# A change to a kernel

A Trainium2 kernel in Tile. Each change is traced through the code before it is run; then its result is given, and at the end why.

## The inputs

From the reference program:

~~~python
D_MODEL = 1024
BATCH = 1
SEQ = 256
DEPTH = 2
HEAD_DIM = 64
CONV_CH = 512
CONV_K = 3
FOX_HEADS = 8
FOX_WIDTH = FOX_HEADS * HEAD_DIM
EVEN_IN = 3 * CONV_CH + 3 * FOX_WIDTH + FOX_HEADS
Q_BLOCK = 128
NSA_GROUPS = 4
NSA_HPG = 4
NSA_HEADS = NSA_GROUPS * NSA_HPG
NSA_WIDTH = NSA_HEADS * HEAD_DIM
NSA_KV = NSA_GROUPS * HEAD_DIM
CMP_LEN = 32
CMP_STRIDE = 16
SLC_LEN = 64
SLC_TOPN = 16
WINDOW = 512
SLC_QCHUNK = 16
ODD_IN = NSA_WIDTH + 6 * NSA_KV + 3 * NSA_HEADS
REL_BUCKETS = 32
REL_MAX_DIST = 128
PEER_HEADS = 8
PEER_NKEYS = 128
PEER_EXPERTS = PEER_NKEYS * PEER_NKEYS
PEER_QDIM = 128
PEER_TOPK = 16
PEER_CHUNK = 128
N_EVEN = (DEPTH + 1) // 2
N_ODD = DEPTH // 2
EPS = 1e-6
NEG_INF = -1e30
FORCE_SCORE = 1e6
SSD_HEADS = 16
SSD_HEAD_DIM = 64
SSD_WIDTH = SSD_HEADS * SSD_HEAD_DIM
SSD_GROUPS = 4
SSD_STATE = 128
CONV_K_2 = 4
SSD_CHUNK = 128
CONV_DIM = SSD_WIDTH + 2 * SSD_GROUPS * SSD_STATE
ATT_HEADS = 16
ATT_HEAD_DIM = 64
ATT_WIDTH = ATT_HEADS * ATT_HEAD_DIM
def setup_inputs(seed=0):
    out = dict(first_inputs(seed))
    for name, value in second_inputs(seed + 1).items():
        if name != "x":
            out[name + "_2"] = value
    return out
def setup_inputs(seed=0):
    import zlib
    import numpy as np
    out = dict(_drawn_inputs(seed))
    spreads = {}
    factors = {'even_q_g': 7.801,
     'even_k_g': 7.219,
     'odd_b_gate': 8.0,
     'odd_q_g': 8.0,
     'odd_k_g': 8.0,
     'odd_cmp_pos': 3.285,
     'ffn1_norm_2': 4.248,
     'd_skip_2': 110.36,
     'ssd_norm_2': 14.15,
     'q_norm_2': 23.1,
     'k_norm_2': 101.307,
     'ffn2_norm_2': 6.113,
     'conv_b_2': 3.493,
     'dt_bias_2': 2.946,
     'a_log_2': 3.393}
    for name, (base, spread) in spreads.items():
        noise = np.random.default_rng([zlib.crc32(name.encode()), seed]).standard_normal(out[name].shape)
        drawn = base * np.exp(spread * noise) if base else spread * noise
        out[name] = jnp.asarray(drawn.astype(out[name].dtype))
    for name, factor in factors.items():
        out[name] = (out[name] * factor).astype(out[name].dtype)
    return out
~~~

## The kernel

This version passes the check below. Parts that the changes do not touch are left out, as marked.

~~~python
from contextlib import ExitStack
from itertools import chain
import numpy as np
import concourse.bacc as bacc
import concourse.bass as bass
import concourse.tile as tile
from concourse import mybir
from concourse.bass_utils import run_bass_kernel_spmd
F32 = mybir.dt.float32
F32R = mybir.dt.float32r
BF = mybir.dt.bfloat16
F16 = mybir.dt.float16
# ... lines 13 to 15 left out
OP = mybir.AluOpType
AX = mybir.AxisListType
PSUM = bass.MemoryType.PSUM
DRAM = bass.MemoryType.DRAM
T = 256
# ... lines 21 to 23 left out
NEG = -1e30
# ... lines 25 to 35 left out
CONST = {}
def _consts():
    at = 0
    for name, n in (("ident", 128), ("esel", 62), ("tval", 2), ("gsel", 7)):
        CONST[name] = (at, n)
        at += n
    return at
N_CONST = _consts()
class Net:
    def __init__(self, tc, io, ctx):
        self.tc, self.nc, self.io = tc, tc.nc, io
        self.keep = ctx.enter_context(tc.tile_pool(name="keep", bufs=1, reuse_waits="tile"))
        self.bufs = {}
        self.buffers(ctx, w_raw=2, w_hi=3, w_lo=3)
        self.nrm = ctx.enter_context(tc.tile_pool(name="norm", bufs=1, reuse_waits="tile"))
        self.first = ExitStack()
        self.dram = ctx.enter_context(tc.tile_pool(name="dram", bufs=1, space=DRAM))
        self.tmp = self.first.enter_context(tc.tile_pool(name="tmp", bufs=1, reuse_waits="tile"))
        self.nlo = 0
        self.pattern = "VVP"
        self.side = "right"
        self.ahead = None
        self.enter = None
        nc = self.nc
        k = self.keep
        self.silc = self.tmp.tile([128, D], F32, name="silc")
        cv = io["cvec"]
        nc.scalar.dma_start(self.silc, bass.AP(tensor=cv.tensor, offset=cv.offset, ap=[[0, 128], [1, D]]))
# ... lines 64 to 70 stand in the diff
        nc.vector.memset(self.eps, EPS)
        self.mods = k.tile([128, 96], F32, name="mods")
        self.mcol = k.tile([128, 32], F32, name="mcol")
        self.ones = k.tile([128, 1], F32, name="ones")
        nc.vector.memset(self.ones, 1.0)
        self.xh = k.tile([128, NB, T], F32R, name="xh")
        self.xl = k.tile([128, NB, T], F32R, name="xl")
        self.ident = self.c("ident")
        self.identr = k.tile([16, 16], F32R, name="identr")
        nc.vector.tensor_copy(self.identr, self.ident[:16, :16])
        self.esel = self.c("esel")
        self.gsel = self.c("gsel")
    def c(self, name):
        a, n = CONST[name]
        return self.cst[:, a:a + n]
    def s(self, name, i=None, n=1, p=128):
        a, w = SMALL[name]
        if i is None:
            return self.sm[:p, a:a + w]
        return self.sm[:p, a + i:a + i + n]
    def other(self):
        return "left" if self.side == "right" else "right"
    def buffers(self, ctx, **more):
        for name, n in more.items():
            pool = ctx.enter_context(self.tc.tile_pool(name=f"{name}{len(self.bufs)}", bufs=n, reuse_waits="tile"))
            self.bufs[name] = self.bufs.get(name, []) + [pool] * n
    def buffer(self, name, shape, dtype):
        pools = self.bufs[name]
# ... lines 99 to 111 left out
    def split(self, src, n=D):
        hi = self.buffer("w_hi", [128, D], F32R)
        lo = self.buffer("w_lo", [128, D], F32R)
        self.nc.scalar.activation(hi[:, :n], src, AF.Copy)
        self.sub(lo[:, :n], src, hi[:, :n].bitcast(F32))
        return hi, lo
    def units(self, ap):
# ... lines 119 to 122 left out
    def prefetch(self, ap):
        u = self.units(ap)
# ... lines 125 to 127 left out
    def stage_units(self, ap):
        u, self.ahead = self.ahead or self.units(ap), None
        return u
    def mm3(self, ps, wh, wl, xh, xl, start, stop):
        mm = self.nc.tensor.matmul
        mm(ps, wh, xh, start=start, stop=False, skip_group_check=True)
        mm(ps, wh, xl, start=False, stop=False, skip_group_check=True)
        mm(ps, wl, xh, start=False, stop=stop, skip_group_check=True)
# ... lines 136 to 143 left out
    def gemm_rows(self, pss, units, x=None):
        xh, xl = x or (self.xh, self.xl)
        for u in range(4):
            hi, lo = next(units)
            for cc in range(2):
                c = 2 * u + cc
                sl = slice(cc * 512, cc * 512 + 512)
                for tt in range(2):
                    ts = slice(tt * 128, tt * 128 + 128)
                    self.mm3r(pss[tt], xh[:, c, ts], xl[:, c, ts], hi[:, sl], lo[:, sl], c == 0, c == NB - 1)
    def mm3r(self, ps, xh, xl, wh, wl, start, stop):
        mm = self.nc.tensor.matmul
        mm(ps, xh, wh, start=start, stop=False, skip_group_check=True)
        mm(ps, xh, wl, start=False, stop=False, skip_group_check=True)
        mm(ps, xl, wh, start=False, stop=stop, skip_group_check=True)
# ... lines 159 to 176 left out
    def norm_start(self, a, ps):
        nc = self.nc
        if a is not None:
            self.sum = self.nrm.tile([128, T], F32, name="sum", bufs=2)
        def square(c):
            sq = self.sum if a is not None and c == 0 else self.nrm.tile([128, T], F32, name="sq", bufs=4)
            nc.scalar.activation(sq, self.x[:, c], AF.Square)
            if a is None:
                nc.tensor.matmul(ps, self.ones.to_broadcast([128, 128]), sq, start=c == 0, stop=c == NB - 1)
                if c == NB - 1:
                    self.r = self.rstd(self.nrm, ps, [128, T], D)
            elif c:
                nc.gpsimd.tensor_tensor(self.sum, self.sum, sq, op=OP.add)
        def block(c):
            if a is None:
                return square(c)
            nc.scalar.activation(self.xh[:, c], self.x[:, c], AF.Copy, scale=a(c))
# ... lines 194 to 199 left out
    def rms(self, ps):
        self.nc.tensor.matmul(ps, self.ones.to_broadcast([128, 128]), self.sum, start=True, stop=True)
        return self.rstd(self.nrm, ps, [128, T], D)
    def norm(self, a, b, blocks=range(NB)):
        nc = self.nc
        for c in blocks:
            t = self.nrm.tile([128, T], F32, name="sq", bufs=4)
# ... lines 207 to 210 left out
    def head_stat(self, tmp, ps, src, b, nb, w, start=None, stop=None):
        sq = self.nrm.tile([128, T], F32, name="sq", bufs=4)
        self.nc.scalar.activation(sq[:, :w], src, AF.Square)
        self.nc.tensor.matmul(ps, self.esel[:, 30 - 2 * b:30 - 2 * b + 2 * nb], sq[:, :w],
# ... lines 215 to 233 left out
    def ada_block(self, u, pool, bufs):
        nc = self.nc
        t = pool.tile([128, D], F32, name="ada", bufs=bufs)
        nc.sync.dma_start(t, self.io["ada"][u])
        nc.vector.scalar_tensor_tensor(t, t, 1.0, self.silc, op0=OP.mult, op1=OP.mult,
                                       accum_out=self.mods[:, u:u + 1])
    def ada(self, n):
        for _ in range(min(n, 96 - self.ada_at)):
            self.ada_block(self.ada_at, self.tmp, 2)
            self.ada_at += 1
# ... lines 244 to 267 left out
    def attend(self, W, ps, mult, vrow, pv, o):
# ... lines 269 to 283 left out
        pt = self.tp.tile([128, 512], F32, name="tp")
# ... lines 285 to 288 left out
        nc.scalar.activation(pts, pt[:, :384], AF.Copy)
        mm = nc.tensor.matmul
        mm(pv[o:o + 64, :], vrow[0], pts[:, 0:256], start=True, stop=False, skip_group_check=True)
        mm(pv[o:o + 64, 128:256], vrow[1], pts[:, 256:384], start=False, stop=True, skip_group_check=True)
    def parts(self, yh, yl, src):
        self.nc.scalar.activation(yh, src, AF.Copy)
        self.nc.vector.tensor_tensor(yl, src, yh.bitcast(F32), op=OP.subtract)
def even_mixer(E):
    nc, tc, io = E.nc, E.tc, E.io
    with ExitStack() as ctx:
        S = ctx.enter_context(tc.tile_pool(name="ev", bufs=1, reuse_waits="tile"))
        W = ctx.enter_context(tc.tile_pool(name="evw", bufs=2, reuse_waits="tile"))
        yh = S.tile([128, NB, T], F32R, name="yh")
        yl = S.tile([128, NB, T], F32R, name="yl")
        qk = S.tile([128, 8, T], F32, name="qk")
        units = E.stage_units(io["even_in"])
        with ExitStack() as ctx2:
            E.pattern = "P"
            A = ctx2.enter_context(tc.tile_pool(name="ada1", bufs=6, reuse_waits="tile"))
            acc = E.accs(ctx2.enter_context(tc.tile_pool(name="acc", bufs=1, space=PSUM, reuse_waits="tile")))
            if E.ada_at == 0:
                for c in range(NB):
                    E.ada_block(NB + c, A, 6)
                    E.ada_block(c, A, 6)
                    E.norm(*E.ada_norm(0, 0, c, 1), [c])
                    E.accum(acc, next(units), E.xh[:, c], E.xl[:, c], c == 0, c == NB - 1)
                E.ada_at = 2 * NB
            for u in range(8):
                nc.scalar.activation(qk[:, u], acc[u // 2][:, u % 2], AF.Copy)
        with ExitStack() as ctx2:
            at = ctx2.enter_context(tc.tile_pool(name="at", bufs=2, space=PSUM, reuse_waits="tile"))
            pvp = ctx2.enter_context(tc.tile_pool(name="pv", bufs=1, space=PSUM, reuse_waits="tile"))
            E.tp = ctx2.enter_context(tc.tile_pool(name="tp", bufs=1, space=PSUM, reuse_waits="tile"))
# ... lines 322 to 343 stand in the diff
            bf = E.s("b_f", 0, p=8)
            z = S.tile([8, T], F32, name="z")
            e = S.tile([8, T], F32, name="e")
            e1 = S.tile([8, T], F32, name="e1")
            l = S.tile([8, T], F32, name="l")
            one = S.tile([8, T], F32, name="one")
            nc.vector.memset(one, 1.0)
            nc.scalar.activation(z, ps[:8], AF.Abs, bias=bf)
            nc.scalar.activation(e, z, AF.Exp, scale=-1.0)
            nc.vector.tensor_scalar(z, ps[:8], bf, 0.0, op0=OP.add, op1=OP.min)
            log1p(E, l, e, e1)
            nc.vector.tensor_tensor(z, l, z, op=OP.subtract)
            cum = S.tile([8, 384], F32, name="cum")
            nc.vector.tensor_tensor_scan(cum[:, 128:], one, z, 0.0, op0=OP.mult, op1=OP.add)
            nc.vector.tensor_copy(cum[:, :128], cum[:, 128:256])
            for u in range(8):
                ps = at.tile([128, T], F32, name="at")
# ... lines 361 to 372 stand in the diff
                for hf in range(2):
                    h, o = 2 * blk + hf, 64 * hf
                    ps = at.tile([128, 384], F32, name="at")
                    m = nc.tensor.matmul
                    m(ps, E.ident[:8, h:h + 1].to_broadcast([8, 128]), cum, start=True, stop=False,
                      skip_group_check=True)
                    m(ps, identb, maskb, start=False, stop=False, skip_group_check=True)
                    m(ps[:, 0:128], qk[o:o + 64, blk, 0:128], qk[o:o + 64, 4 + blk, 0:128], start=False, stop=False,
                      skip_group_check=True)
                    m(ps[:, 128:384], qk[o:o + 64, blk, 128:256], qk[o:o + 64, 4 + blk], start=False, stop=True,
# ... lines 383 to 388 stand in the diff
                    E.gemm(ps, next(units))
                    if k and blk < 4:
                        E.ada(1)
                    if k == 0:
                        cc = W.tile([128, T], F32, name="cc")
                        nc.scalar.activation(cc, ps, AF.Copy)
                    elif k == 1:
                        u = W.tile([128, T], F32, name="u")
                        nc.vector.tensor_tensor(u, ps, cc, op=OP.mult)
                        cv = W.tile([128, T], F32, name="cv")
                        wcol = lambda j: E.s("conv_w", blk * 3 + j)
                        nc.vector.tensor_scalar(cv, u, wcol(2), None, op0=OP.mult)
                        for j in (1, 0):
                            d = 2 - j
                            nc.vector.scalar_tensor_tensor(cv[:, d:], u[:, :T - d], wcol(j), cv[:, d:], op0=OP.mult,
                                                           op1=OP.add)
                    else:
                        nc.vector.tensor_tensor(cv, ps, cv, op=OP.mult)
                        E.parts(yh[:, blk], yl[:, blk], cv)
        with tc.tile_pool(name="acc", bufs=1, space=PSUM, reuse_waits="tile") as ap:
            acc = E.accs(ap)
            units = E.units(io["even_out"])
            for k in range(8):
                E.accum(acc, next(units), yh[:, k], yl[:, k], k == 0, k == 7)
            E.pattern = "VVP"
            E.ada_add(16, 8)
            E.residual(acc, lambda n: E.mods[:, 16 + n:17 + n], ap, "norm_ps")
def log1p(E, out, e, t):
    nc = E.nc
    nc.vector.tensor_scalar(t, e, 1.0, None, op0=OP.add)
    nc.scalar.activation(out, t, AF.Ln)
    nc.vector.scalar_tensor_tensor(e, t, 1.0, e, op0=OP.subtract, op1=OP.subtract)
    nc.vector.reciprocal(t, t)
    nc.vector.tensor_tensor(e, e, t, op=OP.mult)
    nc.vector.tensor_tensor(out, out, e, op=OP.subtract)
def ffn(E, i, half):
    nc, tc, io = E.nc, E.tc, E.io
    with ExitStack() as ctx:
        W = ctx.enter_context(tc.tile_pool(name="ffw", bufs=2, reuse_waits="tile"))
        acc = E.accs(ctx.enter_context(tc.tile_pool(name="acc", bufs=1, space=PSUM, side=E.side, reuse_waits="tile")))
        mm = ctx.enter_context(tc.tile_pool(name="mm", bufs=4, space=PSUM, side=E.other(), reuse_waits="tile"))
        units = E.stage_units(io[f"ffn{half}_{i}"])
        NF = 22
        def drain(k, hh, hl):
            E.accum(acc, next(units), hh, hl, k == 0, k == NF - 1)
# ... lines 434 to 446 left out
        for k in range(NF):
            pg = mm.tile([128, T], F32, name="mm")
            pu = mm.tile([128, T], F32, name="mm")
            if k == 0:
                E.gemms([pg, pu], [next(units), next(units)])
# ... lines 452 to 454 left out
            E.gemm(pg, next(units))
            if k == 1:
                E.gemm(pu, next(units))
# ... lines 458 to 460 left out
            if k > 1:
                E.gemm(pu, next(units))
# ... lines 463 to 467 left out
def peer(E, l):
    nc, tc, io = E.nc, E.tc, E.io
# ... lines 470 to 472 left out
    with ExitStack() as ctx:
        K = ctx.enter_context(tc.tile_pool(name="pk", bufs=1, reuse_waits="tile"))
        mm = ctx.enter_context(tc.tile_pool(name="mm", bufs=2, space=PSUM, reuse_waits="tile"))
        g2 = ctx.enter_context(tc.tile_pool(name="g2", bufs=2, space=PSUM, reuse_waits="tile"))
        acc = E.accs(ctx.enter_context(tc.tile_pool(name="acc", bufs=1, space=PSUM, reuse_waits="tile")))
        ring = K.tile([128, NR * NK, T], F32, name="ring")
        iota = K.tile([128, 128], BF, name="iota")
        ui = E.units(io["peer_u"][l])
        back = iter(())
        def up(k):
            for j in range(NK):
                next(back, None)
                ps = mm.tile([128, T], F32, name="mm")
                E.gemm(ps, next(ui))
                nc.scalar.activation(ring[:, k % NR * NK + j], ps, AF.Gelu_apprx_tanh)
        vi = E.units(io["peer_v"][l])
        V = ctx.enter_context(tc.tile_pool(name="wv", bufs=2, reuse_waits="tile"))
        def down(k, ada=False):
            for j in range(0, NK, 2):
                if ada:
                    E.ada(1)
                wh = V.tile([128, 2, T], F32R, name="wh")
                wl = V.tile([128, 2, T], F32R, name="wl")
                at = k % NR * NK + j
                E.parts(wh, wl, ring[:, at:at + 2])
                for jj in range(2):
                    n = k * NK + j + jj
                    next(back, None)
# ... lines 501 to 509 stand in the diff
            sv = Q.tile([128, 2, 8, 2, 16], F32, name="sv")
            si = Q.tile([128, 2, 8, 2, 16], U32, name="si")
            cv = Q.tile([128, 2, 8, 16], F32, name="cv")
            ci = Q.tile([128, 2, 8, 16], U32, name="ci")
            def top(vals, idx, src, n):
                s2 = W.tile([128, 128], F32, name="s2", bufs=1)[:, :n]
                nc.vector.max(vals[:, 0:8], src)
                nc.vector.max_index(idx[:, 0:8], vals[:, 0:8], src)
                nc.vector.match_replace(s2, vals[:, 0:8], src, -3e38)
                nc.vector.max(vals[:, 8:16], s2)
                nc.vector.max_index(idx[:, 8:16], vals[:, 8:16], s2)
            wq = E.stage_units(io["peer_wq"][l])
            firsts = [mm.tile([128, T], F32, name="mm"), mm.tile([128, T], F32, name="mm"),
                      g2.tile([128, T], F32, name="g2")]
            E.gemms(firsts, [next(wq) for _ in range(3)])
            for h in range(8):
                if h < 3:
                    ps = firsts[h]
                else:
                    ps = mm.tile([128, T], F32, name="mm")
                    E.gemm(ps, next(wq))
                q = E.nrm.tile([128, T], F32, name="sq", bufs=4)
                nc.scalar.activation(q, ps, AF.Copy)
                for p in range(2):
                    sp = g2.tile([128, 2, 128], F32, name="g2")
                    for tt in range(2):
                        nc.tensor.matmul(sp[:, tt], q[p * 64:p * 64 + 64, tt * 128:tt * 128 + 128],
                                         keys[p * 64:p * 64 + 64], start=tt == 0, stop=True, skip_group_check=True)
                    nc.scalar.activation(s[:, :, h, p], sp, AF.Copy)
                for tt in range(2):
                    for p in range(2):
                        top(sv[:, tt, h, p], si[:, tt, h, p], s[:, tt, h, p], 128)
# ... lines 542 to 551 left out
            for tt in range(2):
                for h in range(8):
                    top(cv[:, tt, h], ci[:, tt, h], cand[:, tt * 8 + h], 50)
# ... lines 555 to 561 left out
            c = E.nrm.tile([128, T], F32, name="sq", bufs=4).bitcast(BF)[:, :256]
# ... lines 563 to 579 left out
            for p in range(2):
                for tt in range(2):
                    eq = W.tile([128, 128, 16], BF, name="eq", bufs=1)
                    nc.vector.tensor_tensor(eq, ra[:, p, tt * 128:tt * 128 + 128, None].to_broadcast([128, 128, 16]),
                                            iota[:, None, 0:16].to_broadcast([128, 128, 16]), op=OP.is_equal)
                    eqh = eq.rearrange("p (h k) a -> p h k a", h=8)
                    nc.vector.tensor_tensor(eqh, eqh, sib[:, tt, :, p, None, :].to_broadcast([128, 8, 16, 16]),
# ... lines 587 to 589 left out
                    nc.vector.tensor_tensor(ij[:, p, tt], eq[:, :, 0], eq[:, :, 1], op=OP.add)
            ijt = E.nrm.tile([128, 2, T], BF, name="rs_v256")
            g12 = E.nrm.tile([128, 2, T], F16, name="rs_r256")
# ... lines 593 to 596 left out
            for tt in range(2):
                sl = slice(tt * 128, tt * 128 + 128)
                nc.tensor.transpose(tr[:, 0, sl], ij[:, 0, tt], E.ident)
                nc.tensor.transpose(tr[:, 1, sl], ij[:, 1, tt], E.ident)
                nc.tensor.transpose(tr2[:, 0, sl], exv[:, tt], E.ident)
# ... lines 602 to 610 left out
        def weigh(j0, nj):
            for t0 in range(0, T, 512 // nj):
                nt = min(512 // nj, T - t0)
                sh = [128, nt, nj]
                o = [E.nrm.tile([128, 512], F16, name=n, bufs=b)[:, :nt * nj].rearrange("p (t j) -> p t j", j=nj)
                     for n, b in (("sum", 2), ("sq", 4), ("sq", 4))]
                nc.vector.tensor_tensor(o[0], JT[:, t0:t0 + nt, None].to_broadcast(sh),
                                        iota[:, None, j0:j0 + nj].to_broadcast(sh), op=OP.is_equal)
# ... lines 619 to 630 left out
        for t0 in range(0, T, TB):
            nc.vector.tensor_tensor(OI[:, t0:t0 + TB], IT[:, t0:t0 + TB, None].to_broadcast([128, TB, 128]),
                                    iota[:, None, :].to_broadcast([128, TB, 128]), op=OP.is_equal, saturate=False)
        for _ in weigh(0, 32):
            pass
        up(2)
        E.pattern = "VP"
        up(3)
        up(4)
        back = weigh(32, 48)
        E.pattern = "PPV"
        down(0)
        up(5)
        down(1)
        for _ in back:
            pass
        E.pattern = "VP"
        up(6)
        down(2, True)
        up(7)
        E.pattern = "P"
        back = weigh(80, 48)
        down(3)
        down(4)
        for _ in back:
            pass
        E.pattern = "VP"
        for k in range(5, 8):
            down(k, k < 7)
        E.ada(96)
        E.pattern = "VVP"
        u0 = l * 48 + 40
        E.ada_add(u0, 8)
        E.residual(acc, lambda n: E.mods[:, u0 + n:u0 + n + 1], g2, "g2")
def relative_lines(E, pool):
    nc, io = E.nc, E.io
    mm_ = nc.tensor.matmul
# ... lines 668 to 677 stand in the diff
        nc.vector.tensor_tensor(rest, tab, tb[:, 0], op=OP.subtract)
        nc.vector.tensor_copy(tb[:, 1], rest)
        nc.vector.tensor_tensor(rest, rest, tb[:, 1], op=OP.subtract)
        nc.vector.tensor_copy(tb[:, 2], rest)
        ps = pool.tile([128, 512], F32, name="tp")
        for k in range(3):
            mm_(ps[:16, :384], tb[:, k], oh[:, :384], start=k == 0, stop=k == 2)
        line = B.tile([16, 384], F32, name="line")
        nc.vector.tensor_copy(line, ps[:16, :384])
        E.lines = E.dram.tile([16, 384], F32, name="lines")
        nc.gpsimd.dma_start(E.lines, line)
        ps = pool.tile([128, 2, 16, 16], F32, name="tp")
        for ti in range(2):
            for n in range(16):
                o = 384 + ti * 128 - 16 * n + 240
                for k in range(3):
                    mm_(ps[:, ti, n], oh[:, o:o + 128], tb[:, k], start=ti + n + k == 0, stop=k == 2,
                        skip_group_check=True)
        biasc = B.tile([128, 2, 16, 16], F32, name="biasc")
        nc.vector.tensor_copy(biasc.rearrange("p t h n -> p t n h"), ps)
        E.biasc = E.dram.tile([128, 512], F32, name="biasc_d")
        nc.gpsimd.dma_start(E.biasc, biasc.rearrange("p t h n -> p (t h n)"))
def odd_mixer(E):
    nc, tc, io = E.nc, E.tc, E.io
    mm_ = nc.tensor.matmul
    with ExitStack() as ctx:
        S = ctx.enter_context(tc.tile_pool(name="od", bufs=1, reuse_waits="tile"))
        W = ctx.enter_context(tc.tile_pool(name="odw", bufs=3, reuse_waits="tile"))
# ... lines 706 to 710 left out
        pvp = ctx.enter_context(tc.tile_pool(name="pv", bufs=1, space=PSUM, reuse_waits="tile"))
        tp = ctx.enter_context(tc.tile_pool(name="tp", bufs=1, space=PSUM, reuse_waits="tile"))
# ... lines 713 to 727 left out
        units = E.stage_units(io["odd_in"])
        ctx3 = ctx.enter_context(ExitStack())
        if True:
            mm = ctx3.enter_context(tc.tile_pool(name="mm", bufs=3, space=PSUM, reuse_waits="tile"))
            st = ctx3.enter_context(tc.tile_pool(name="st", bufs=1, space=PSUM, reuse_waits="tile"))
            C = ctx3.enter_context(tc.tile_pool(name="cmp", bufs=1, reuse_waits="tile"))
# ... lines 734 to 738 left out
            firsts = [mm.tile([128, T], F32, name="mm") for _ in range(3)]
            E.gemms(firsts, [next(units) for _ in range(3)])
            k2s = []
            for kv in range(2):
# ... lines 743 to 747 left out
                for u in range(2):
                    if 2 * kv + u < 3:
                        ps = firsts[2 * kv + u]
                    else:
                        ps = mm.tile([128, T], F32, name="mm")
                        E.gemm(ps, next(units))
                    for hf in range(2):
                        src = ps[hf * 64:hf * 64 + 64]
                        nc.scalar.activation(k2[0:64, 2 * u + hf], src, AF.Copy)
                        nc.vector.tensor_copy(k2[64:128, 2 * u + hf, :T - 1], src[:, 1:])
            stat = st.tile([16, 2, T], F32, name="stat")
            for u in range(4):
                ps = mm.tile([128, T], F32, name="mm")
                E.gemm(ps, next(units))
                nc.scalar.activation(kq[:, u], ps, AF.Copy)
# ... lines 763 to 774 left out
            ps = mm.tile([128, T], F32, name="mm")
# ... lines 776 to 780 left out
            ps = tp.tile([128, 2, 48], F32, name="tp")
            for tt in range(2):
                nc.tensor.transpose(ps[:, tt], gt[:, tt * 128:tt * 128 + 128], E.ident[:48, :48])
# ... lines 784 to 788 left out
            ps2 = [mm.tile([128, 512], F32, name="mm") for _ in range(2)]
            E.gemm_rows(ps2, units)
            for tt in range(2):
                nc.scalar.activation(vr[:, tt], ps2[tt], AF.Copy)
            for k in range(8):
                ps = tp.tile([128, 2, T], F32, name="tp")
                mm_(ps, anti, y2[:, 2 * k:2 * k + 2], start=True, stop=True)
                nc.scalar.activation(bias[:, 2 * k:2 * k + 2], ps, AF.Copy)
            kvc = []
            for kv, k2 in enumerate(k2s):
                ps = tp.tile([64, 5, 15], F32, name="tp")
# ... lines 800 to 805 left out
                ps = tp.tile([64, 4, 15], F32, name="tp")
                mm_(ps, w2[:, kv], mid, start=True, stop=True)
                r = C.tile([64, 4, 15], F32, name=f"kvc{kv}")
                nc.scalar.activation(r, ps, AF.Copy)
                kvc.append(r)
            sq = C.tile([64, 4, 15], F32, name="ksq")
            nc.scalar.activation(sq, kvc[0], AF.Square)
            ps = tp.tile([64, 60], F32, name="tp")
            mm_(ps, E.ones[:64].to_broadcast([64, 64]), sq.rearrange("p g n -> p (g n)"), start=True, stop=True)
# ... lines 815 to 822 left out
            ps = tp.tile([128, 4, 64], F32, name="tp")
            for g in range(4):
                nc.tensor.transpose(ps[:, g], vrep[:, g].rearrange("p a b -> p (a b)"), E.ident[:64, :64])
            nc.scalar.activation(vcr, ps, AF.Copy)
        def queries(half):
            stat = st.tile([16, 2, T], F32, name="stat")
            for u in range(4):
                ps = mm.tile([128, T], F32, name="mm")
                E.gemm(ps, next(units))
                nc.scalar.activation(q[:, half * 4 + u], ps, AF.Copy)
                E.head_stat(W, stat[:8, 0], q[:, half * 4 + u], u, 4, T)
            r = E.rows(S, "rq", E.rstd(E.nrm, stat[:8, 0], [8, T], 64, scale=0.125))
# ... lines 835 to 839 left out
        def attend(a):
            pcs = []
            for hf in range(2):
                g, o = 2 * a + hf, 64 * hf
                ps = tp.tile([128, 2, 4, 16], F32, name="tp")
# ... lines 845 to 861 left out
                ps = tp.tile([128, 2, 128], F32, name="tp")
# ... lines 863 to 865 left out
                nc.scalar.activation(pct.rearrange("p (t q) -> p t q", t=2), ps, AF.Copy)
                pcs.append(pct)
            for j in range(4):
                u = a * 4 + j
                pv = pvp.tile([128, T], F32, name="pv")
                for hf in range(2):
# ... lines 872 to 897 left out
                    for br in range(2):
                        pt = tp.tile([128, 384], F32, name="tp")
# ... lines 900 to 903 left out
                        if br == 0:
                            nc.scalar.activation(pts, pt, AF.Copy)
# ... lines 906 to 908 left out
                        mm_(pv[o:o + 64], vr[:, 0, vs], pts[:, :256], start=br == 0, stop=False, skip_group_check=True)
                        mm_(pv[o:o + 64, 128:], vr[:, 1, vs], pts[:, 256:], start=False, stop=False,
                            skip_group_check=True)
                    mm_(pv[o:o + 64], vcr[32 * j:32 * j + 32, g], pcs[hf][32 * j:32 * j + 32], start=False,
                        stop=True, skip_group_check=True)
                E.parts(yh[:, u], yl[:, u], pv)
# ... lines 915 to 918 left out
        acc = E.accs(ctx.enter_context(tc.tile_pool(name="acc", bufs=1, space=PSUM, reuse_waits="tile")))
        attend(1)
        units = E.units(io["odd_out"])
        for k in range(8):
            E.accum(acc, next(units), yh[:, k], yl[:, k], k == 0, k == 7)
        E.ada_add(48 + 16, 8)
        E.residual(acc, lambda n: E.mods[:, 64 + n:65 + n], at, "at")
def second_mixer(E, i):
    nc, tc, io = E.nc, E.tc, E.io
    mm_ = nc.tensor.matmul
    at0 = SMALL["mix_norm"][0] + 8 * i
    with ExitStack() as ctx:
        S = ctx.enter_context(tc.tile_pool(name="sx", bufs=1, reuse_waits="tile"))
        W = ctx.enter_context(tc.tile_pool(name="sxw", bufs=2, reuse_waits="tile"))
        yh = S.tile([128, 16, T], F32R, name="yh")
        yl = S.tile([128, 16, T], F32R, name="yl")
        at = ctx.enter_context(tc.tile_pool(name="at", bufs=2, space=PSUM, side=E.side, reuse_waits="tile"))
        pvp = ctx.enter_context(tc.tile_pool(name="pv", bufs=1, space=PSUM, side=E.side, reuse_waits="tile"))
        E.tp = tp = ctx.enter_context(tc.tile_pool(name="tp", bufs=1, space=PSUM, side=E.side, reuse_waits="tile"))
        ctx2 = ctx.enter_context(ExitStack())
        mm = ctx2.enter_context(tc.tile_pool(name="mm", bufs=3, space=PSUM, side=E.other(), reuse_waits="tile"))
        st = ctx2.enter_context(tc.tile_pool(name="st", bufs=1, space=PSUM, side=E.other(), reuse_waits="tile"))
        scale = lambda c: E.sm[:, at0 + c:at0 + c + 1]
        units = E.stage_units(io[f"mix_{i}_in"])
        qk = S.tile([128, 16, T], F32, name="qk")
        E.load_bsel(S)
        masks = S.tile([128, 512], F32, name="masks")
# ... lines 946 to 952 stand in the diff
        xn = yh[:, :NB], yl[:, :NB]
        stat = st.tile([16, 2, T], F32, name="stat")
        for u in range(0, 16, 2):
            pss = [mm.tile([128, T], F32, name="mm"),
                   pvp.tile([128, T], F32, name="pv") if u == 2 else mm.tile([128, T], F32, name="mm")]
            ws = [next(units) for _ in range(2)]
            if u == 0:
                E.gemms(pss, ws)
                rms = E.rms(tp.tile([128, T], F32, name="tp"))
            for k in range(2):
                if u:
                    E.gemm(pss[k], ws[k])
                nc.vector.tensor_tensor(qk[:, u + k], pss[k], rms, op=OP.mult)
                E.head_stat(W, stat[:, u // 8], qk[:, u + k], (u + k) % 8, 8, T, start=u + k == 0,
                            stop=(u + k) % 8 == 7)
            if u == 2:
                for c in range(NB):
                    t = E.nrm.tile([128, T], F32, name="sq", bufs=4)
                    nc.vector.scalar_tensor_tensor(t, E.x[:, c], scale(c), rms, op0=OP.mult, op1=OP.mult)
                    E.parts(xn[0][:, c], xn[1][:, c], t)
                dw = W.tile([128, 128], F32, name="dw", bufs=1)
                nc.scalar.dma_start(dw, io[f"mix_{i}_dt"])
                ps = at.tile([128, T], F32, name="at")
                E.gemm(ps[:16], E.split(dw, 128), 16, xn)
                dt, acum = (S.tile([16, T], F32, name=n) for n in ("dt", "acum"))
                e, t1, l, one = (t[:, k] for t in (S.tile([16, 2, T], F32, name=n) for n in ("r_hi", "r_lo"))
                                 for k in range(2))
# ... lines 980 to 1004 left out
        for half in range(2):
            pv = [mm.tile([128, 512], F32, name="mm") for _ in range(2)]
            E.gemm_rows(pv, units, xn)
            for tt in range(2):
                nc.scalar.activation(v[:, tt, half * 512:half * 512 + 512], pv[tt], AF.Copy)
        for blk in range(8):
            for u in (blk, 8 + blk):
# ... lines 1012 to 1015 left out
            pv = pvp.tile([128, T], F32, name="pv")
            for hf in range(2):
                h, o = 2 * blk + hf, 64 * hf
                ps = at.tile([128, 384], F32, name="at")
                mm_(ps, identb, maskb, start=True, stop=False, skip_group_check=True)
                mm_(ps[:, 0:128], qk[o:o + 64, blk, 0:128], qk[o:o + 64, 8 + blk, 0:128], start=False, stop=False,
                    skip_group_check=True)
                mm_(ps[:, 128:384], qk[o:o + 64, blk, 128:256], qk[o:o + 64, 8 + blk], start=False, stop=True,
                    skip_group_check=True)
                E.attend(W, ps, mult, [v[:, tt, h * 64:h * 64 + 64] for tt in range(2)], pv, o)
            E.parts(yh[:, 8 + blk], yl[:, 8 + blk], pv)
# ... lines 1027 to 1035 left out
        for u in range(16):
            ps = mm.tile([128, T], F32, name="mm")
            E.gemm(ps, next(units), x=xn)
# ... lines 1039 to 1047 left out
            if u == 7:
                for g in range(4):
                    ps = tp.tile([128, 384], F32, name="tp")
# ... lines 1051 to 1056 left out
                    nc.scalar.activation(cv3[:, 1], ps3[:, 1], AF.Copy, scale=0.25)
                xr = S.tile([128, 2, D], F32, name="bc")
            elif u >= 8 and u % 4 == 3:
                for tt in range(2):
                    ps = tp.tile([128, 512], F32, name="tp")
                    for k in range(4):
                        nc.tensor.transpose(ps[:, k * 128:k * 128 + 128], xs[:, u - 11 + k, tt * 128:tt * 128 + 128],
                                            E.ident)
                    nc.scalar.activation(xr[:, tt, (u - 11) * 128:(u - 7) * 128], ps, AF.Copy, scale=0.5)
        z = S.tile([128, 8, T], F32, name="v")
        for u in range(8):
            ps = mm.tile([128, T], F32, name="mm")
            E.gemm(ps, next(units), x=xn)
# ... lines 1070 to 1072 left out
        stat = tp.tile([16, 2, T], F32, name="tp")
        for blk in range(8):
            g = blk // 2
            pv = pvp.tile([128, T], F32, name="pv")
            for hf in range(2):
                h, o = 2 * blk + hf, 64 * hf
# ... lines 1079 to 1089 left out
                mm_(pv[o:o + 64], xr[:, 0, hs], m[:, :256], start=True, stop=False, skip_group_check=True)
                mm_(pv[o:o + 64, 128:], xr[:, 1, hs], m[:, 256:], start=False, stop=True, skip_group_check=True)
            y = W.tile([128, T], F32, name="y")
            nc.vector.scalar_tensor_tensor(y, xs[:, blk], skip[:, blk:blk + 1], pv, op0=OP.mult, op1=OP.add)
            nc.vector.scalar_tensor_tensor(z[:, blk], y, 0.5, z[:, blk], op0=OP.mult, op1=OP.mult)
            sq = E.nrm.tile([128, T], F32, name="sq", bufs=4)
            nc.scalar.activation(sq, z[:, blk], AF.Square)
            mm_(stat[:4, 0], E.gsel[:, 3 - g:7 - g], sq, start=blk == 0, stop=blk == 7)
        units = E.units(io[f"mix_{i}_out"])
        for k in range(8, 16):
            E.accum(acc, next(units), yh[:, k], yl[:, k], k == 8, False)
        r = E.rows(S, "r", E.rstd(E.nrm, stat[:4, 0], [4, T], 256), lambda t: t[:4, 0], [16, 2, T])
        for blk in range(8):
            g = blk // 2
            if blk % 2 == 0:
# ... lines 1105 to 1107 left out
            nc.vector.scalar_tensor_tensor(y, z[:, blk], E.s("ssd_norm", i * 8 + blk), ps, op0=OP.mult, op1=OP.mult)
            E.parts(yh[:, blk], yl[:, blk], y)
        for blk in range(8):
            E.accum(acc, next(units), yh[:, blk], yl[:, blk], False, blk == 7)
        E.residual(acc, 1.0)
        E.side = E.other()
STAGES = ("ada0", "even", "peer0", "odd", "peer1") + tuple(f"{n}_{i}" for i in range(2) for n in ("ffn1", "mix", "ffn2"))
def build(tc, io, out, stages=STAGES):
    with ExitStack() as ctx:
        E = Net(tc, io, ctx)
# ... lines 1118 to 1120 left out
        if "adaall" in stages:
            E.ada_start()
            E.ada(96)
# ... lines 1124 to 1126 left out
        for i in range(2):
            for h in (1, 2):
                todo[f"ffn{h}_{i}"] = (f"ffn{h}_{i}", (f"ffn{h}_norm", 8 * i), lambda E, i=i, h=h: ffn(E, i, h))
            todo[f"mix_{i}"] = (f"mix_{i}_in", ("mix_norm", 8 * i), lambda E, i=i: second_mixer(E, i))
        def enter(name, pool=None, tile=None):
            ap, scale, _ = todo[name]
# ... lines 1133 to 1139 left out
        with tc.tile_pool(name="norm_ps", bufs=1, space=PSUM) as pool:
# ... lines 1141 to 1143 left out
        for name, nxt in zip(names, names[1:] + [None]):
            if name == "odd" and "lines" in stages:
                with tc.tile_pool(name="tp", bufs=1, space=PSUM, reuse_waits="tile") as tp:
                    relative_lines(E, tp)
# ... lines 1148 to 1166 left out
def buckets(r):
    m = np.maximum(r, 1).astype(np.float32)
    large = 16 + (np.log(m / np.float32(16)) / np.float32(np.log(8.0)) * np.float32(16)).astype(np.int32)
    b = np.where(r < 16, r, np.minimum(large, 31))
    b = np.where(r < 0, 32, b)
    return (np.arange(33)[:, None] == b[None]).astype(np.float32)
def layout(a):
# ... lines 1174 to 1176 left out
    o["xT"] = g["x"][0].reshape(T, NB, 128).transpose(2, 1, 0)
    o["cvec"] = g["c"]
    o["ada"] = g["ada_w"].reshape(2, D, 48, 128).transpose(0, 2, 3, 1).reshape(96, 128, D)
# ... lines 1180 to 1191 left out
    for h in (1, 2):
        for i in range(2):
# ... lines 1194 to 1198 left out
            o[f"ffn{h}_{i}"] = pairs(np.stack(seq + [down[20], down[21]]))
# ... lines 1200 to 1210 left out
    o["rel"] = np.concatenate([g["rel_table"], np.full((1, 16), NEG, f)])
# ... lines 1212 to 1246 left out
    put("a_log", g["a_log_2"].T)
    put("pos", rep(g["odd_cmp_pos"][0].reshape(64, 64)))
    o["small"] = sm
    cst = np.zeros((128, N_CONST), f)
    def putc(name, v):
        at, n = CONST[name]
        cst[:v.shape[0], at:at + n] = v
    p = np.arange(128)
    putc("ident", np.eye(128, dtype=f))
    es = np.zeros((128, 62), f)
    es[p, 30 + p // 64] = 1
    putc("esel", es)
    putc("tval", np.stack([p >= 31, p >= 0], 1).astype(f))
    gs = np.zeros((128, 7), f)
    gs[:, 3] = 1
    putc("gsel", gs)
    o["cst"] = cst
    bs = np.zeros((16, 8, 128), f)
    for h in range(16):
        bs[h, h // 2, (h % 2) * 64:(h % 2) * 64 + 64] = 1
    o["bsel"] = bs.reshape(16, 1024)
    o["iota"] = np.broadcast_to(p.astype(f)[None], (128, 128))
    neg = np.where(p[:, None] >= p[None, :], 0, NEG).astype(f)
    o["causal"] = np.concatenate([neg, 0 * neg, neg], 1)
    o["anti"] = np.eye(128, dtype=f)[::-1]
    s = np.arange(384)
    o["buckets"] = np.concatenate([buckets(255 - s), buckets(np.arange(496) - 271)], 1)
    t, k = np.arange(256)[:, None], np.arange(256)[None]
# ... lines 1275 to 1280 stand in the diff
    nc = bacc.Bacc("TRN2", target_bir_lowering=False, num_devices=1)
    io = {n: nc.dram_tensor(n, a.shape, mybir.dt.from_np(a.dtype), kind="ExternalInput").ap() for n, a in arrays.items()}
    out = nc.dram_tensor("y", (128, NB, T), F32, kind="ExternalOutput").ap()
    with tile.TileContext(nc) as tc:
        build(tc, io, out)
    res = run_bass_kernel_spmd(nc, [arrays], core_ids=[0])
    y = np.asarray(res.results[0]["y"])
    return np.ascontiguousarray(y.transpose(2, 1, 0).reshape(1, T, D))
~~~

## The check

Each version is built for the chip and then run in the instruction-level simulator with its race detector on. The run must end, and the outputs must be finite and agree with the reference within bounds. A version can fail by a data race, a semaphore race, a deadlock, NaN or inf, wrong values, a read of memory that it has not written, or a refusal by the build. The simulator fills memory that was never written with NaN and refuses most reads of bytes that still belong to an earlier tile. Tile gives a tile its slot at its first write; tiles of one tag take their slots in the order in which the code first writes them, while other ready work may be reordered; a deadlock over slots is found when the kernel is built.

## Change 1, to the kernel above

~~~diff
--- before.py
+++ after.py
@@ -64,7 +64,7 @@
         self.cst = k.tile([128, N_CONST], F32, name="cst")
         nc.scalar.dma_start(self.cst, io["cst"])
         self.x = k.tile([128, NB, T], F32, name="x")
-        nc.scalar.dma_start(self.x, io["xT"])
+        nc.sync.dma_start(self.x, io["xT"])
         self.sm = k.tile([128, N_SMALL], F32, name="sm")
         nc.scalar.dma_start(self.sm, io["small"])
         self.eps = k.tile([128, 1], F32, name="eps")
@@ -322,22 +322,24 @@
             mm = ctx2.enter_context(tc.tile_pool(name="mm", bufs=3, space=PSUM, reuse_waits="tile"))
             st = ctx2.enter_context(tc.tile_pool(name="st", bufs=1, space=PSUM, reuse_waits="tile"))
             E.load_bsel(S)
-            masks = S.tile([128, 384], F32, name="masks")
-            nc.scalar.dma_start(masks, io["causal"])
             maskb = S.tile([128, 384], BF, name="maskb")
-            nc.vector.tensor_copy(maskb, masks)
+            nc.gpsimd.dma_start(maskb, io["causal"])
             identb = S.tile([128, 128], BF, name="identb")
             nc.vector.tensor_copy(identb, E.ident)
             fw = S.tile([128, 64], F32, name="fw")
             nc.scalar.dma_start(fw, io["even_f"])
+            v = S.tile([128, 2, 512], F32, name="v")
+            pv = [mm.tile([128, 512], F32, name="mm") for _ in range(2)]
+            E.gemm_rows(pv, units)
             stat = st.tile([16, 2, T], F32, name="stat")
             for u in range(8):
                 E.head_stat(W, stat[:8, u // 4], qk[:, u], u % 4, 4, T, start=u == 0, stop=u % 4 == 3)
+            for tt in range(2):
+                nc.scalar.activation(v[:, tt], pv[tt], AF.Copy)
             E.ada(4)
             r = E.rstd(W, stat[:8], [8, 2, T], 64)
             nc.vector.tensor_scalar(r[:, 0], r[:, 0], 0.125, None, op0=OP.mult)
             r = E.rows(S, "r", r)
-            relative_lines(E, E.tp)
             w = E.split(fw, 64)
             ps = mm.tile([128, T], F32, name="mm")
             E.gemm(ps[:8], w, 8)
@@ -361,12 +363,6 @@
                 E.spread2(ps, r, u // 4, u % 4)
                 nc.vector.scalar_tensor_tensor(qk[:, u], qk[:, u], E.s("e_q_g" if u < 4 else "e_k_g", 0), ps,
                                                op0=OP.mult, op1=OP.mult)
-            v = S.tile([128, 2, 512], F32, name="v")
-            pv = [mm.tile([128, 512], F32, name="mm") for _ in range(2)]
-            E.gemm_rows(pv, units)
-            for tt in range(2):
-                nc.scalar.activation(v[:, tt], pv[tt], AF.Copy)
-            E.ada(4)
             for blk in range(4):
                 E.ada(2)
                 pv = pvp.tile([128, T], F32, name="pv")
@@ -383,6 +379,7 @@
                       skip_group_check=True)
                     E.attend(W, ps, None, [v[:, tt, h * 64:h * 64 + 64] for tt in range(2)], pv, o)
                 E.parts(yh[:, 4 + blk], yl[:, 4 + blk], pv)
+            relative_lines(E, E.tp)
             for blk in range(4):
                 for k in range(3):
                     ps = mm.tile([128, T], F32, name="mm")
@@ -501,9 +498,7 @@
                     E.accum(acc, next(vi), wh[:, jj], wl[:, jj], n == 0, n == 127)
         E.pattern = "P"
         with tc.tile_pool(name="route", bufs=1, reuse_waits="tile") as Q, tc.tile_pool(name="routew", bufs=2, reuse_waits="tile") as W:
-            iof = E.nrm.tile([128, T], F32, name="sq", bufs=4)[:, :128]
-            nc.scalar.dma_start(iof, io["iota"])
-            nc.vector.tensor_copy(iota, iof)
+            nc.gpsimd.dma_start(iota, io["iota"])
             keys = Q.tile([128, 128], F32, name="keys")
             nc.scalar.dma_start(keys, io["keys"][l])
             s = ring[:, 64:80].rearrange("p (t h) (s k) -> p t h s k", t=2, s=2)
@@ -668,10 +663,8 @@
     with E.tc.tile_pool(name="odb", bufs=1, reuse_waits="tile") as B:
         tab = B.tile([33, 16], F32, name="tab")
         nc.gpsimd.dma_start(tab, io["rel"])
-        ohf = B.tile([33, 880], F32, name="ohf")
-        nc.gpsimd.dma_start(ohf, io["buckets"])
         oh = B.tile([33, 880], BF, name="oh")
-        nc.vector.tensor_copy(oh, ohf)
+        nc.gpsimd.dma_start(oh, io["buckets"])
         tb = B.tile([33, 3, 16], BF, name="tb")
         rest = B.tile([33, 16], F32, name="rest")
         nc.vector.tensor_copy(tb[:, 0], tab)
@@ -946,7 +939,7 @@
         nc.scalar.dma_start(masks, io["dilate"])
         mult, tri = masks[:, :384], masks[:, 384:]
         maskb = S.tile([128, 384], BF, name="maskb")
-        nc.vector.tensor_scalar(maskb, mult, 0.0, NEG, op0=OP.is_equal, op1=OP.mult)
+        nc.gpsimd.dma_start(maskb, io["dilate_mask"])
         identb = S.tile([128, 128], BF, name="identb")
         nc.vector.tensor_copy(identb, E.ident)
         v = S.tile([128, 2, D], F32, name="v")
@@ -1275,6 +1268,7 @@
     d = t - k
     n = ((d >= 0) & (d <= 128)).astype(f) + ((d >= 0) & (d % 4 == 0)) + ((d >= 0) & (d % 16 == 0))
     o["dilate"] = np.concatenate([n[:128, :128], n[128:], (p[:, None] <= p[None])], 1).astype(f)
+    o["dilate_mask"] = np.where(o["dilate"][:, :384] == 0, NEG, 0).astype(f)
     return {k: np.ascontiguousarray(v) for k, v in o.items()}
 def kernel(**inputs):
     arrays = layout(inputs)
~~~

### Trace

1. The diff, hunk by hunk.
 - `Net.__init__`: the load of `self.x` moves from the scalar queue to the sync queue.
 - `even_mixer`, set-up: `masks` (F32) is removed, and `maskb` (BF [128,384]) is loaded directly from `io["causal"]` on gpsimd.
 - The same hunk: `v`, two `mm` tiles and `E.gemm_rows(pv, units)` now precede `stat`. The copies into `v` follow the `head_stat` loop. `relative_lines` is taken out here.
 - `even_mixer`, after `spread2`: the old `v` block is removed, and an `E.ada(4)` goes with it.
 - `even_mixer`, after the attention loop: `relative_lines(E, E.tp)` is added.
 - `peer`: `iof` is removed (tag `sq`), and `iota` (BF) is loaded on gpsimd.
 - `relative_lines`: `ohf` is removed, and `oh` (BF [33,880]) is loaded on gpsimd.
 - `second_mixer`: `maskb` comes from `io["dilate_mask"]` on gpsimd instead of from a `tensor_scalar`.
 - `layout`: `o["dilate_mask"]` is added.

2. `self.x` on sync. The shape and the destination are unchanged. The later readers, such as the `AF.Square` of `self.x[:, c]`, are ordered by Tile through the tile's write, whichever queue issued the load. Nothing relied on the scalar queue's order. Closed.

3. The casting loads. Four DMAs go from F32 DRAM to BF SBUF: `causal`, `iota`, `buckets` and `dilate_mask`. The Trainium skill's DMA page ties a cast during DMA to the gpsimd path, and all four are on `nc.gpsimd`.
 - `causal` is `concatenate([neg, 0 * neg, neg], 1)`, 128 x 384. `0 * NEG` is a signed zero, so it is finite. -1e30 is within bf16 range.
 - `iota` holds 0 to 127, exact in bf16.
 - `buckets` is 33 x (384 + 496 = 880) of zeros and ones, and `oh` is [33, 880].
 The shapes match. Closed.

4. `dilate_mask`. The old line computed `(mult == 0) * NEG` on `masks[:, :384]`. The new array is `np.where(o["dilate"][:, :384] == 0, NEG, 0).astype(f)`, which has the same values and columns. `o["dilate"]` is assigned on the line above, and `io` is built from every entry of `arrays`, so the name exists. `mult` is still loaded by `nc.scalar.dma_start(masks, io["dilate"])`. Closed.

5. The moved value projection: does it take the right units? In both versions the first eight `next(units)` go to `E.accum`, c = 0 to 7. `gemm_rows` then takes four (u = 0 to 3). Between the old and new places only `E.gemm(ps[:8], w, 8)` runs, on `E.split(fw, 64)`, and that takes none. The convolution loop still takes the following 4 x 3 = 12. The order of the units is kept.

6. PSUM slots. The tag `mm` has 3 slots. `pv[0]` and `pv[1]` take two, at [128,512] F32, which is 2 KiB or one bank each. The next `mm` tile is the [128,T] one for the gate gemm, which fits the third slot. The later convolution tiles need slots back from `pv`, and those are released by `nc.scalar.activation(v[:, tt], pv[tt], AF.Copy)`, which depends only on `gemm_rows`. The banks are at 2, pv 1, tp 1, mm 3 and st 1, which makes 8 in all, as before. In `gemm_rows`, c = 0 carries `start` over the full 512 columns of its own bank, so no other group shares those bits. No cycle of slots appears.

7. `relative_lines` moved. It uses the tag `tp` (1 slot) after the last `attend`, whose `pt` is read by the copy into `pts`, so the slot frees. Its tiles, [128,512] and [128,2,16,16], are one bank each. `E.lines` and `E.biasc` are still created inside `even_mixer`, before `odd_mixer` is reached. With `ohf` gone its pool is smaller. `E.tp` is still open at that point, inside `ctx2`. Closed.

8. The removed `E.ada(4)`: who writes the columns of `mods`? `ada_block(u)` writes `accum_out=self.mods[:, u:u + 1]`, and `ada(n)` advances `ada_at` by n. The count before the change:
 - the first loop writes columns 0 to 15, then `E.ada_at = 2 * NB` = 16;
 - the first `E.ada(4)`: 20;
 - the second `E.ada(4)`: 24;
 - the attention loop, `E.ada(2)` for blk = 0 to 3: 32;
 - the convolution loop, `E.ada(1)` for k = 1, 2 and blk = 0 to 3: 40.
 After the change the same sum without the second call ends at 36. Columns 36 to 39 are not written when `even_mixer` ends.

9. Does anything need columns 36 to 39 before they are written? `layout` cuts each layer's `ada_w` into 48 blocks of 128, so six vectors of eight columns. The first norm needs 0 to 15. The first gate is `E.mods[:, 16 + n:17 + n]`, columns 16 to 23. The gate of `peer` starts at `u0 = l * 48 + 40`, columns 40 to 47. That leaves 24 to 39 for the shift and scale of the norm in front of `peer`. The old total of 40 is exactly what this norm needs, and the new total is 4 short.

10. Could a later call close the gap in time? In `peer` the printed calls are `E.ada(1)` inside `down(k, ada)`, first used by `down(2, True)`, and `E.ada(96)` near the end. The query projection `E.gemms(firsts, ...)`, which reads the normed `xh`, and `up(2)` come before them. So the printed calls write column 36 only after the norm has been applied. The later write cannot order an earlier read: Tile takes that pair as a write after a read. The bodies of `ada_add`, `ada_norm`, `residual` and `enter`, and three lines at the top of `peer`, are left out; on the printed lines nothing fills the four columns.

11. What the read would return. `mods` is a `keep` tile with one buffer, and no memset of it is printed. Columns 36 to 39 hold the simulator's fill for unwritten bytes. These scales cover the last four blocks of 128 channels, so the fill would enter `xh`, and then every product of the peer projection. This read precedes any effect on the output and does not depend on the schedule.

12. `iota` in `peer`: the tile is [128,128] BF and the source has the same shape. Removing `iof` drops one rotation of the tag `sq`, which has four slots, and the later `sq` tiles are independent of it. Closed.

13. Weighing. The casts, the queue change, the moved projection, the moved `relative_lines` and the new mask all close on printed lines. One fault stands: `ada_at` reaches 36 where the norm before `peer` needs 40, so four `mods` columns are read before anything writes them, on every schedule. The remaining doubt is an unseen catch-up call in the omitted helpers. The forecast is a failure by a read of unwritten memory, with NaN as its consequence.

Verdict before the run: it reads memory that it has not written, or goes out of bounds (chance of passing: 23 in 100).

### Result

The version read memory that it had not written, or went out of bounds.

~~~text
RuntimeError: Attempt to read data for sbuf tensor mods_85 (id: 11) accessed memory that's partially uninitialized
~~~

## Trying a fix

Steps 8 and 9 found this fault. `mods_85` is their tile `mods`; the message names no columns, but "partially uninitialized" fits 36 to 39. A repair must supply four more blocks before `peer`; the old place, before the attention loop, leaves every move of the change intact.

~~~diff
--- before.py
+++ after.py
@@ -364,4 +364,5 @@
                 nc.vector.scalar_tensor_tensor(qk[:, u], qk[:, u], E.s("e_q_g" if u < 4 else "e_k_g", 0), ps,
                                                op0=OP.mult, op1=OP.mult)
+            E.ada(4)
             for blk in range(4):
                 E.ada(2)
~~~

`ada_at` again goes 16, 20, 24, 32, 40, so columns 36 to 39 are written before `even_mixer` ends. The call adds no tag: its blocks rotate through the two `ada` buffers of `tmp` as before. What remains is a fault that the early stop hid, in the moved projection, the late `relative_lines` or a casting load. Their slots and values held in the trace, so a pass is likely. Chance of passing: 88 in 100.

The patched version passed the check.

The pass confirms that four more blocks before `peer` suffice and that the early stop hid no fault that this check catches. It does not show which columns were read, prove the casts or moves one by one, or cover a chip, where the patched version was not run. The patch cures the fault and gives up only the deletion of the second `E.ada(4)`. Raising the remaining `E.ada(4)` to `E.ada(8)` would supply the same count.

## Why change 1 failed

The deciding rule, that a read such as this one of `mods` must follow a write of its bytes, comes from the check's text. Before the change, the second `E.ada(4)`, which stood with the old `v` block, kept it. Tile can order a read after a write that the code issues before it; it cannot supply a write that is missing there or that the code issues only later. A chip would likely be harmed (not run): by the code, those columns would hold leftover bytes in place of the modulation.

The trace in hindsight. Step 8 decided it, and its count stands. Step 5's "only" is too strong: `head_stat`, `E.ada(4)`, `E.rows` and `E.spread2` also stand between the two places. None of them is handed `units`, so its order of the units is not affected. Step 9 inferred the need for columns 24 to 39 from the neighbouring gates, but stated "exactly what this norm needs" as fact, although the lines that read them are left out.

Step 11's "These scales" is a guess, since the printed lines do not show whether 36 to 39 hold the scale or the shift. Its path through `xh` was not reached: the simulator stopped at the read.

Steps 9 to 11 rest on the left-out bodies of `ada_norm`, `ada_add`, `residual` and `enter`. The result settles step 10's doubt: no hidden call had filled all the columns by the time they were read. The pass of the patched version supports the count of 40, without showing that every one of columns 36 to 39 is needed.

To carry over. When a moved or deleted block carries a call that advances a shared counter, such as `E.ada(4)`, recount the counter up to each later consumer and compare it with the columns that consumer needs. Here the first gate, columns 16 to 23, was still supplied, so a recount that stopped at the next consumer would have missed the fault.
